# A change to a kernel

A Trainium2 kernel in raw Bass. Each change is traced through the code before it is run; then its result is given, and at the end why.

## The inputs

From the reference program:

~~~python
D_MODEL = 1024
BATCH = 1
SEQ = 2048
DEPTH = 1
DEC_BATCH = 8
DEC_SEQ = 8
PAST_LEN = 2048
PAGE_SIZE = 128
HEAD_DIM = 64
MIX_WIDTH = D_MODEL
A_WIDTH = 3 * MIX_WIDTH // 8
A_HEADS = A_WIDTH // HEAD_DIM
B_WIDTH = 3 * MIX_WIDTH // 8
B_HEADS = B_WIDTH // HEAD_DIM
B_KV_HEADS = B_HEADS // 3
B_KV_WIDTH = B_KV_HEADS * HEAD_DIM
C_WIDTH = MIX_WIDTH - A_WIDTH - B_WIDTH
A_PATTERNS = ((128, 1), (512, 4), (2048, 16))
A_MAX_WINDOW = 2048
B_WINDOW = 128
CONV_WIDTH = 3
FF_DIM = 4 * D_MODEL
NUM_BUCKETS = 32
MAX_DISTANCE = 2048
BLOCK = 128
EPS = 1e-6
SCALE = 1.0 / math.sqrt(HEAD_DIM)
_IN_SIZES = (A_WIDTH, A_WIDTH, A_WIDTH, B_WIDTH, B_KV_WIDTH, B_KV_WIDTH, C_WIDTH, C_WIDTH, C_WIDTH)
IN_WIDTH = sum(_IN_SIZES)
IN_SPLITS = tuple(int(s) for s in np.cumsum(_IN_SIZES)[:-1])
kernel_name = 'hybrid_dilated_swa_conv_decoder_step'
_drawn_inputs = setup_inputs
def setup_inputs(seed: int = 0) -> dict:
    key = jax.random.key(seed)
    ks = jax.random.split(key, 20)
    f32 = jnp.float32
    buf_a = min(A_MAX_WINDOW, PAST_LEN)
    buf_b = min(B_WINDOW, PAST_LEN)
    def nrm(k, shape, s=1.0):
        return s * jax.random.normal(k, shape, f32)
    return {
        'x_prompt': nrm(ks[0], (BATCH, SEQ, D_MODEL)),
        'x_sample': nrm(ks[1], (DEC_BATCH, DEC_SEQ, D_MODEL)),
        'cache_a_k': nrm(ks[2], (DEPTH, DEC_BATCH, buf_a, A_HEADS, HEAD_DIM)),
        'cache_a_v': nrm(ks[3], (DEPTH, DEC_BATCH, buf_a, A_HEADS, HEAD_DIM)),
        'cache_b_k': nrm(ks[4], (DEPTH, DEC_BATCH, buf_b, B_KV_HEADS, HEAD_DIM)),
        'cache_b_v': nrm(ks[5], (DEPTH, DEC_BATCH, buf_b, B_KV_HEADS, HEAD_DIM)),
        'state_conv': nrm(ks[6], (DEPTH, DEC_BATCH, CONV_WIDTH - 1, C_WIDTH)),
        'w_in': nrm(ks[7], (DEPTH, D_MODEL, IN_WIDTH), D_MODEL ** -0.5),
        'w_out': nrm(ks[8], (DEPTH, MIX_WIDTH, D_MODEL), MIX_WIDTH ** -0.5),
        'conv_w': nrm(ks[9], (DEPTH, CONV_WIDTH, C_WIDTH), 0.5),
        'b_sinks': nrm(ks[10], (DEPTH, B_HEADS)),
        'rel_bias': nrm(ks[11], (NUM_BUCKETS, A_HEADS + B_HEADS), 0.5),
        'g_mix_pre': 1.0 + nrm(ks[12], (DEPTH, D_MODEL), 0.1),
        'g_mix_post': 1.0 + nrm(ks[13], (DEPTH, D_MODEL), 0.1),
        'w_up': nrm(ks[14], (DEPTH, D_MODEL, FF_DIM), D_MODEL ** -0.5),
        'w_down': nrm(ks[15], (DEPTH, FF_DIM, D_MODEL), FF_DIM ** -0.5),
        'g_mlp_pre': 1.0 + nrm(ks[16], (DEPTH, D_MODEL), 0.1),
        'g_mlp_post': 1.0 + nrm(ks[17], (DEPTH, D_MODEL), 0.1),
    }
def setup_inputs(seed=0):
    import zlib
    import numpy as np
    out = dict(_drawn_inputs(seed))
    spreads = {}
    factors = {}
    for name, (base, spread) in spreads.items():
        noise = np.random.default_rng([zlib.crc32(name.encode()), seed]).standard_normal(out[name].shape)
        drawn = base * np.exp(spread * noise) if base else spread * noise
        out[name] = __import__('jax').numpy.asarray(drawn.astype(out[name].dtype))
    for name, factor in factors.items():
        out[name] = (out[name] * factor).astype(out[name].dtype)
    return out
~~~

## The kernel

This version passes the check below. Parts that the changes do not touch are left out, as marked.

~~~python
from contextlib import ExitStack
import math
import numpy as np
import concourse.bass as bass
from concourse import mybir
F32 = mybir.dt.float32
F32R = mybir.dt.float32r
ALU = mybir.AluOpType
ACT = mybir.ActivationFunctionType
AX = mybir.AxisListType.X
P = 128
D = 1024
SEQ = 2048
DEC_B, DEC_T = 8, 8
DEC = DEC_B * DEC_T
TOK = SEQ + DEC
TILES = SEQ // P
HD = 64
AH, BH, KVH = 6, 6, 2
AW = AH * HD
BW = BH * HD
KVW = KVH * HD
CW = D - AW - BW
PAST = 2048
BWIN = 128
IN_W = 3 * AW + BW + 2 * KVW + 3 * CW
FBLK = IN_W // P
DBLK = D // P
# ... lines 29 to 32 left out
BUCKETS = 32
# ... lines 34 to 38 left out
    engine.nop(nofuse=True)
def f32(ap):
    return ap.bitcast(F32)
class Phase:
# ... lines 43 to 50 left out
    def sb(self, name, shape, dt=F32):
        return self.ctx.enter_context(self.nc.sbuf_tensor(f"{self.name}_{name}", shape, dt))
    def banks(self, name, n):
        return [self.ctx.enter_context(self.nc.psum_tensor(f"{self.name}_{name}{i}", [P, 512], F32)) for i in range(n)]
    def sem(self, name):
        self.semaphores.append(self.nc.alloc_semaphore(f"{self.name}_{name}"))
        return self.semaphores[-1]
    def sems(self, name, n):
        return [self.sem(f"{name}{i}") for i in range(n)]
    def block(self):
        return self.ctx.enter_context(self.nc.Block())
def copy_cache(engine, cache, out, b, pieces, done):
    rows, width = cache.shape[2], cache.shape[3] * cache.shape[4]
    cache, out = (a.rearrange("l b t h e -> (l b) (t h e)") for a in (cache, out))
    frm = cache[:, DEC_T * width:].rearrange("b (x n) -> b x n", x=pieces)
    to = out[:, 0:(rows - DEC_T) * width].rearrange("b (x n) -> b x n", x=pieces)
    engine.dma_start(to[b], frm[b]).then_inc(done, 16)
REACH = PAST + 2 * DEC_T
# ... lines 69 to 72 left out
PART_W = HD + 2
def project(nc, d):
    ORDER = (CC0, CX0, CB0, CC0 + 1, CX0 + 1, CB0 + 1, BK0, BV0, AK0, AK0 + 1, AK0 + 2, AV0, AV0 + 1, AV0 + 2,
             BQ0, BQ0 + 1, BQ0 + 2, AQ0, AQ0 + 1, AQ0 + 2)
# ... lines 77 to 84 stand in the diff
    NCHUNK = len(SOURCES)
# ... lines 86 to 91 stand in the diff
        return ORDER[i] in (AQ0, AQ0 + 1, AQ0 + 2, BQ0, BQ0 + 1, BQ0 + 2)
    def is_key(i):
        return ORDER[i] in (AK0, AK0 + 1, AK0 + 2, BK0)
    def kept(i):
        return is_query(i) or is_key(i)
    def stores_before(i):
        return sum(kept(x) for x in range(i % 2, i, 2))
    def row_chunks(v):
        return ((15, 1), (16, 1)) if v == 0 else ((0, 4), (4, 4), (8, 4), (12, 4), (16, 1))
    def rows_before(v):
        return sum(len(row_chunks(x)) for x in range(v))
    NROWS = rows_before(KV_BLOCKS)
    def kv_col(v):
        return (2 * AW, 2 * AW + KVW, 0, P, 2 * P, AW, AW + P, AW + 2 * P)[v]
    def row_dmas(x):
        v = max(y for y in range(KV_BLOCKS) if rows_before(y) <= x)
        t0, n = row_chunks(v)[x - rows_before(v)]
        return 2 if v == 1 and t0 == 12 else 1
    def rows_out_before(x):
        return 16 * sum(row_dmas(y) for y in range(x % ROWS, x, ROWS))
    with Phase(nc, "pj") as ph:
# ... lines 113 to 121 stand in the diff
        w_hi = ph.sb("w_hi", [P, 2, DBLK, P], F32R)
        w_lo = ph.sb("w_lo", [P, 2, DBLK, P], F32R)
        proj = ph.sb("proj", [P, 2, TOK])
# ... lines 125 to 139 stand in the diff
        ends_rows = rows[0:2 + 2 * DEC_B, 0, 0:CW]
        const_in = ph.sem("const_in")
        gain_in = ph.sem("gain_in")
        table_in = ph.sem("table_in")
        state_in = ph.sem("state_in")
        hot_in = ph.sems("hot_in", 2)
        table_ones = ph.sem("table_ones")
        source_mm = ph.sem("source_mm")
        source_sb = ph.sem("source_sb")
        source_out = ph.sems("source_out", 2)
# ... lines 150 to 162 stand in the diff
        w_in = ph.sems("w_in", 2)
# ... lines 164 to 171 stand in the diff
        rows_out = ph.sems("rows_out", ROWS)
        u_ready = ph.sem("u_ready")
        conv_step = ph.sem("conv_step")
# ... lines 175 to 179 left out
        new_out = ph.sem("new_out")
        xp = d["x_prompt"].rearrange("b (n p) c -> (b n) p c", p=P)
        xs = d["x_sample"].rearrange("b t c -> (b t) c")
        wv = d["w_in"].rearrange("l (k p) (f m) -> (l f) p k m", p=P, m=P)
        hot = {"far_exact": d["c_bucket_a"], "near": d["c_bucket_near"], "far": d["c_bucket_far"]}
        source = {"far_exact": d["source"], "near": d["source_near"], "far": d["source_far"]}
# ... lines 186 to 194 stand in the diff
                engine.wait_ge(u_ready, 1 + (ORDER[b] - CC0))
            elif ORDER[b] in (CX0, CX0 + 1):
                engine.wait_ge(u_ready, 1 + (ORDER[b] - CX0))
            elif ORDER[b] in (CB0, CB0 + 1):
                engine.wait_ge(conv_done, 1 + (ORDER[b] - CB0))
            if KV_FIRST <= b < KV_FIRST + KV_BLOCKS:
# ... lines 201 to 222 stand in the diff
                    s, col = y % ROWS, kv_col(v)
                    sp.wait_ge(rows_ready, y + 1)
                    at = rows[:, s, 0:n * P].rearrange("p (n c) -> p n c", c=P)
                    if t0 == TILES:
                        sp.dma_start(d["kv"][SEQ:, col:col + P], rows[0:DEC, s, 0:P]).then_inc(rows_out[s], 16)
                        continue
                    if v == 0:
                        sp.dma_start(d["o_b_k_p"].rearrange("l b t h e -> (l b t) (h e)"), rows[:, s, 0:P]).then_inc(rows_out[s], 16)
                        continue
                    to = (d["kv"] if v == 1 else (d["o_a_k_p"] if v < 5 else d["o_a_v_p"]).rearrange(
                        "l b t h e -> (l b t) (h e)"))
                    c0 = col if v == 1 else col % AW
# ... lines 235 to 249 stand in the diff
                if 1 <= i <= FBLK and kept(i - 1):
# ... lines 251 to 296 stand in the diff
                    pe.wait_ge(w_lo_ready, i + 1)
# ... lines 298 to 307 stand in the diff
                    pe.matmul(acc[g][:, 0:n], w_hi[:, i % 2, k, :], h_hi[:, k, cols], start=(k == 0), stop=False)
                    pe.matmul(acc[g][:, 0:n], w_hi[:, i % 2, k, :], h_lo[:, k, cols], start=False, stop=False)
                    last = pe.matmul(acc[g][:, 0:n], w_lo[:, i % 2, k, :], h_hi[:, k, cols], start=False, stop=(k == DBLK - 1))
                last.then_inc(acc_ready, 1)
            def turn_rows(v, c):
                y = rows_before(v) + c
# ... lines 314 to 321 stand in the diff
                    pe.wait_ge(ends_copied, 1)
                for j in range(n):
                    t = t0 + j
# ... lines 325 to 334 stand in the diff
            last.then_inc(state_turned, 1)
            def source_chunk(q):
                what, _, n = SOURCES[q]
                m = source_heads(what)
                pe.wait_ge(hot_in[q % 2], 16 * (q // 2 + 1))
# ... lines 340 to 350 stand in the diff
                    if last_tile(g) == t - 1 and g < NG - 1:
# ... lines 352 to 358 stand in the diff
                    product(i, g)
                    v = i - 1 - KV_FIRST
                    if 0 <= v < KV_BLOCKS and g < len(row_chunks(v)):
# ... lines 362 to 367 stand in the diff
        @block.scalar
        def _(act):
            act.dma_start(table[0:BUCKETS, :], d["rel_bias"]).then_inc(table_in, 16)
            act.dma_start(state[0:2 * DEC_B, :], d["state_conv"].rearrange("l b j c -> (l b j) c")).then_inc(state_in, 16)
            act.dma_start(state[2 * DEC_B:, :], d["conv_w"].rearrange("l j c -> (l j) c")).then_inc(state_in, 16)
            def load_hot(q):
                what, c0, n = SOURCES[q]
                if q >= 2:
                    act.wait_ge(source_mm, q - 1)
                act.dma_start(rows[0:BUCKETS + 1, q % 2, 0:n], hot[what][:, c0:c0 + n]).then_inc(hot_in[q % 2], 16)
            def store_source(q):
                what, c0, n = SOURCES[q]
                m = source_heads(what)
# ... lines 381 to 394 stand in the diff
                    z = 2 * t + half
                    act.wait_ge(turned_ready, z + 1)
# ... lines 397 to 413 stand in the diff
                act.wait_ge(rows_turned, y + 1)
                if y < ROWS:
                    act.wait_ge(conv_out, 64)
                else:
                    act.wait_ge(rows_out[y % ROWS], rows_out_before(y))
                m = rows_of(t0)
                nc.scalar.copy(rows[0:m, y % ROWS, 0:n * P], turned[y % 3][0:m, 0:n * P]).then_inc(rows_ready, 1)
# ... lines 421 to 441 stand in the diff
                if ORDER[i - 1] in (CB0, CB0 + 1):
                    c = ORDER[i - 1] - CB0
                    act.wait_ge(conv_done, c + 1)
                    act.dma_start(d["oct"][c], conv).then_inc(conv_out, 16)
                if i == KV_FIRST:
                    act.wait_ge(ends_turned, 1)
                    for s in range(2):
                        act.wait_ge(source_out[s], 16 * (NCHUNK // 2))
                    nc.scalar.copy(ends_rows, turned[0][0:2 + 2 * DEC_B, 0:CW]).then_inc(ends_copied, 1)
                    act.wait_ge(ends_copied, 1)
# ... lines 452 to 459 stand in the diff
            act.wait_ge(conv_out, 64)
# ... lines 461 to 480 stand in the diff
                    z = 2 * t + half
                    dve.wait_ge(hi_ready, z + 1)
                    src = turned[z % 3][:, :].rearrange("p (k m) -> p k m", m=P)
                    at = (slice(None), slice(4 * half, 4 * half + 4), slice(t * P, t * P + n))
                    nc.vector.tensor_tensor(h_lo[at], src[:, :, 0:n], f32(h_hi[at]), ALU.subtract).then_inc(lo_ready, 1)
            def copy_source(q):
# ... lines 487 to 491 left out
                nc.vector.tensor_copy(rows[0:m, 2 + q % 2, 0:n], acc[4 - q % 2][0:m, 0:n]).then_inc(source_sb, 1)
            def split_lo(i):
                dve.wait_ge(w_hi_ready, i + 1)
                nc.vector.tensor_tensor(w_lo[:, i % 2, :, :], w[:, i % 2, :, :], f32(w_hi[:, i % 2, :, :]),
# ... lines 496 to 513 stand in the diff
                c = ORDER[i] - CX0
                cc, cx = proj[:, (i - 1) % 2, :], proj[:, i % 2, :]
                whole(i)
                if c == 0:
                    dve.wait_ge(turned_ready, 2 * XT)
# ... lines 519 to 524 left out
                nc.vector.tensor_tensor(u[:, 2:], cc[:, 0:SEQ], cx[:, 0:SEQ], ALU.mult).then_inc(conv_step, 1)
                nc.vector.tensor_tensor(u_dec[:, :, 2:], by_batch(cc[:, SEQ:]), by_batch(cx[:, SEQ:]), ALU.mult).then_inc(u_ready, 1)
                dve.wait_ge(u_ready, c + 1)
                dve.wait_ge(conv_step, steps + 3)
                nc.vector.tensor_copy(ends[:, c, 0:2], u[:, SEQ:]).then_inc(ends_ready, 1)
                nc.vector.tensor_copy(ends[:, c, 2:].rearrange("p (b j) -> p b j", j=2), u_dec[:, :, DEC_T:]).then_inc(ends_ready, 1)
                for j in range(3):
                    if j:
                        dve.wait_ge(conv_step, steps + 3 + 2 * j)
                    for to, frm in ((conv[:, 0:SEQ], u[:, j:j + SEQ]), (by_batch(conv[:, SEQ:]), u_dec[:, :, j:j + DEC_T])):
                        if j == 0:
                            nc.vector.tensor_scalar(to, frm, taps[:, c, j:j + 1], None, ALU.mult).then_inc(conv_step, 1)
                        else:
                            nc.vector.scalar_tensor_tensor(to, frm, taps[:, c, j:j + 1], to, ALU.mult, ALU.add).then_inc(conv_step, 1)
            def gate(i):
                c = ORDER[i] - CB0
# ... lines 541 to 559 stand in the diff
                if ORDER[i] in (CB0, CB0 + 1):
                    gate(i)
def bucket_rows(distance, window_counts):
# ... lines 563 to 566 left out
    rows = np.zeros((BUCKETS + 1, len(distance)), np.float32)
    count = window_counts(distance)
    seen = count > 0
    rows[bucket[seen], np.nonzero(seen)[0]] = 1.0
    rows[BUCKETS] = np.where(seen, np.log(np.maximum(count, 1).astype(np.float32)), np.float32(MASKED))
    return rows
def a_counts(distance):
    return sum(((distance >= 0) & (distance <= w) & (distance % s == 0)).astype(np.int32)
               for w, s in ((128, 1), (512, 4), (2048, 16)))
def far_counts(distance):
    return sum(((distance >= 0) & (distance <= w) & (distance % s == 0)).astype(np.int32) for w, s in ((512, 4), (2048, 16)))
def b_counts(distance):
    return ((distance >= 0) & (distance <= BWIN)).astype(np.int32)
def attend(nc, d, keep, early):
# ... lines 581 to 583 left out
    GROUPS, RES = 4, 4
    VW = HD + 1
# ... lines 586 to 603 left out
        at = r * GROUPS * P
# ... lines 605 to 622 left out
    RAW = 3
# ... lines 624 to 630 left out
    with Phase(nc, "at") as ph:
        ident = keep.ident
# ... lines 633 to 653 left out
        ones_ready = ph.sem("ones_ready")
        raw_in = ph.sems("raw_in", RAW)
        raw_used = ph.sem("raw_used")
        far_ready = ph.sem("far_ready")
        start_in = ph.sems("start_in", len(PIECES))
        hi_ready = ph.sem("hi_ready")
        near_in = ph.sems("near_in", 2)
        far_in = ph.sems("far_in", 2)
        bias_near_in = ph.sems("bias_near_in", 2)
        bias_far_in = ph.sems("bias_far_in", 2)
# ... lines 664 to 666 left out
        turned = ph.sem("turned")
# ... lines 668 to 670 left out
        stored = ph.sems("stored", STAGES)
        cache_out = ph.sem("cache_out")
        pt_rows = d["pt"].rearrange("f p t -> (f p) t")
        PW = 3 * AH * (VW + 1)
        block = ph.block()
        @block.sync
        def _(sp):
            def load_raw(x, piece=0):
# ... lines 679 to 686 left out
                for half in range(2):
                    to = raw[half * HD:(half + 1) * HD, x % RAW, :]
                    if x < 2:
                        c = PIECES[x + 2 * piece][1]
                        sp.dma_start(to[:, c], pt_rows[row:row + HD, c]).then_inc(start_in[x + 2 * piece], 16)
                    else:
                        sp.dma_start(to, pt_rows[row:row + HD, 0:SEQ]).then_inc(raw_in[x % RAW], 16)
# ... lines 694 to 698 left out
                    frm = bass.AP(d["kv"].tensor, 2 * AW + KVW + h * HD, [[D, P], [P * D, TILES], [1, HD]])
# ... lines 700 to 716 left out
            def store(j):
# ... lines 718 to 720 left out
                if what == "near":
                    to = bass.AP(d["part"].tensor, at, [[PW, P], [P * PW, TILES], [1, VW + 1]])
                    sp.dma_start(to, stage[:, j % STAGES, :, :]).then_inc(stored[j % STAGES], 16)
                else:
                    for g in range(GROUPS):
                        to = bass.AP(d["part"].tensor, g * 4 * P * PW + at, [[RES * PW, P], [PW, RES], [1, VW + 1]])
                        sp.dma_start(to, stage[:, j % STAGES, 4 * g:4 * g + 4, :]).then_inc(stored[j % STAGES], 16)
# ... lines 728 to 738 left out
            sp.dma_start(ident[:], d["c_ident"]).then_inc(keep.ident_in, 16)
# ... lines 740 to 767 left out
        def _(pool):
            nc.gpsimd.memset(v_near[:, :, :, HD:VW], 1.0).then_inc(ones_ready, 1)
            nc.gpsimd.memset(v_far[:, :, :, HD:VW], 1.0).then_inc(ones_ready, 1)
# ... lines 771 to 810 left out
        def _(pe):
# ... lines 812 to 836 left out
            def turn(n):
                tiles = UNITS[n][1]
                pe.wait_ge(exped, n + 1)
                if n >= T_BANKS:
                    pe.wait_ge(t_copied, n - T_BANKS + 1)
                for c in range(0, sum(tile["n"] for tile in tiles), P):
                    last = pe.transpose(turn_ps[n % T_BANKS][:, c:c + P], prob[:, n % PROBS, c:c + P], ident[:])
                last.then_inc(turned, 1)
# ... lines 845 to 865 left out
            pe.wait_ge(ones_ready, 2)
# ... lines 867 to 953 left out
PROMPT_TILES = 4
# ... lines 955 to 960 left out
        self.ident = ph.sb("ident", [P, P])
# ... lines 962 to 1007 left out
def load_conv(engine, d, m, g, j, t0, n):
    to = m.mixed(g)[:, j, AW + BW:AW + BW + 2 * n].rearrange("p (c t) -> p c t", c=2)
# ... lines 1010 to 1061 left out
def out_and_mlp(nc, d, early):
    SPANS = ((0, 512), (512, 512), (1024, 512), (1536, 576))
    NG = len(SPANS)
    GT = max(n for _, n in SPANS)
# ... lines 1066 to 1069 left out
    HALF = D // HALVES
# ... lines 1071 to 1073 left out
    RAW, SPLIT, AHEAD = RAW_SLOTS, 3, 2
# ... lines 1075 to 1077 left out
    MIX_BLOCKS = (AW + BW) // P
# ... lines 1079 to 1154 left out
    RES = [(what, g, j) for what, g in (("x", 0), ("x", 1), ("x1", 0), ("x", 2), ("x1", 1), ("x", 3), ("x1", 2), ("x1", 3))
           for j in range(len(tiles(g)))]
    def tile_of(g, j):
        return sum(len(tiles(y)) for y in range(g)) + j
# ... lines 1159 to 1169 left out
    NV = len(NORMS)
    with Phase(nc, "ml") as ph:
        eps = ph.sb("eps", [P, 1])
        gain = ph.sb("gain", [P, D])
# ... lines 1174 to 1177 left out
        ident, hx, y, raw, raw_in = early.ident, early.hx, early.y, early.raw, early.raw_in
# ... lines 1179 to 1186 left out
        square = ph.sb("square", [P, D])
        sumsq = ph.sb("sumsq", [P, NV])
        rms = ph.sb("rms", [P, NV])
        rstd = ph.sb("rstd", [P, NV])
        up_ps = ph.banks("up", UP_BANKS)
        y_ps = ph.banks("y", Y_BANKS)
        const_in = ph.sem("const_in")
        gain_in = ph.sem("gain_in")
# ... lines 1195 to 1210 left out
        squared = ph.sem("squared")
        rms_ready = ph.sem("rms_ready")
# ... lines 1213 to 1225 left out
        xp = d["x_prompt"].rearrange("b t c -> (b t) c")
        xs = d["x_sample"].rearrange("b t c -> (b t) c")
# ... lines 1228 to 1282 left out
        def _(pool):
# ... lines 1284 to 1293 left out
            def split_lo(n):
                pool.wait_ge(w_hi_ready, n + 1)
                nc.gpsimd.tensor_tensor(split_of(w_lo, n), raw_of(n), f32(split_of(w_hi, n)),
                                        ALU.subtract).then_inc(w_lo_ready, 1)
# ... lines 1298 to 1430 left out
        def _(act):
            def split_hi(n):
                act.wait_ge(raw_in[n // 2 % RAW], 16 * (n // 2 // RAW + 1))
                if n >= SPLIT:
                    wait_used(act, n - SPLIT)
                nc.scalar.copy(split_of(w_hi, n), raw_of(n)).then_inc(w_hi_ready, 1)
            def hi_mix(step):
# ... lines 1438 to 1441 left out
                if k == SAMPLES:
                    to = a_hi[:, 0:MIX_BLOCKS, GT - DEC:GT]
# ... lines 1444 to 1446 left out
            def hi_conv(g):
# ... lines 1448 to 1450 left out
                for c in range(2):
                    col = AW + BW + c * P
                    to = halves(g)[0][:, MIX_BLOCKS + c, 0:PROMPT_TILES * P].rearrange("p (j t) -> p j t", t=P)
# ... lines 1454 to 1492 left out
            def rms_of(which, g, j, src):
                v, m = NORMS.index((which, g, j)), tiles(g)[j][1]
                act.wait_ge(squared, v)
                nc.scalar.activation(square[0:m, :], src, ACT.Square, scale=D ** -0.5,
                                     accum_out=sumsq[0:m, v:v + 1]).then_inc(squared, 1)
# ... lines 1498 to 1581 left out
        def _(dve):
# ... lines 1583 to 1626 left out
            def add_y(step):
# ... lines 1628 to 1630 left out
                for j, (t0, m) in enumerate(tiles(g)):
                    q = FIRST_Q[step] + j
                    to = into[0:m, j, half * HALF:(half + 1) * HALF]
# ... lines 1634 to 1657 left out
            def scale(which, g, j, to, frm, by):
# ... lines 1659 to 1727 left out
        self.ident = ph.sb("ident", [P, P])
        self.ident_in = ph.sem("ident_in")
        self.minus_sink = ph.sb("minus_sink", [QH, 1])
        self.bias = ph.sb("bias", [P, A_KEYS + B_KEYS])
# ... lines 1732 to 1740 left out
        self.const_in = ph.sem("const_in")
# ... lines 1742 to 1753 left out
def load_decode_bias(sp, d, keep, bias_rows, q):
    rows = slice(q * AH, (q + 1) * AH)
# ... lines 1756 to 1781 left out
def decode(nc, d, keep, early):
# ... lines 1783 to 1786 left out
    CHUNK_COLS = ((0, 512), (512, 512), (1024, A_KEYS - 1024), (A_KEYS, B_KEYS))
# ... lines 1788 to 1792 left out
    with Phase(nc, "de") as ph:
        ident = keep.ident
# ... lines 1795 to 1806 left out
        rows = ph.sb("rows", [DEC_T, 2, AW + BW])
# ... lines 1808 to 1831 left out
        rows_out = ph.sems("rows_out", 2)
# ... lines 1833 to 2050 left out
            def invert(b):
                s, at = b % 2, NORM * b
                dve.wait_ge(exped, 2 * (b + 1))
                nc.vector.tensor_copy(total[RIGHT, s, :], total[LEFT, s, :]).then_inc(norm_step, 1)
                dve.wait_ge(norm_step, at + 1)
                nc.vector.reciprocal(inverse[BOTH, :], total[BOTH, s, :]).then_inc(norm_step, 1)
                dve.wait_ge(norm_step, at + 2)
                if b:
                    dve.wait_ge(picked, 2 * b)
                for i in range(2):
                    nc.vector.tensor_scalar(picked_by[BOTH, i, :], keep.pick[BOTH, :], inverse[BOTH, i:i + 1], None, ALU.mult).then_inc(norm_step, 1)
# ... lines 2062 to 2092 left out
    scale = np.ones((P, FBLK), np.float32)
# ... lines 2094 to 2140 left out
    for name, shape in _OUTS:
# ... lines 2142 to 2145 left out
~~~

## The check

Each version is built for the chip and then run in the instruction-level simulator with its race detector on. The run must end, and the outputs must be finite and agree with the reference within bounds. A version can fail by a data race, a semaphore race, a deadlock, NaN or inf, wrong values, a read of memory that it has not written, or a refusal by the build. The simulator fills memory that was never written with NaN and refuses most reads of bytes that still belong to an earlier tile.

## Change 1, to the kernel above

~~~diff
--- before.py
+++ after.py
@@ -77,8 +77,10 @@
     KV_FIRST, KV_BLOCKS = 6, 8
     COLS = ((0, 424), (424, 424), (848, 424), (1272, 424), (1696, 416))
     NG = len(COLS)
-    ACT_G, DVE_G = (0, 2, 4), (1, 3)
     XT = TILES + 1
+    X_SLOTS = 8
+    SPREAD = 4
+    NSPREAD = -(-XT // SPREAD)
     ROWS = 4
     SOURCES = ([("far_exact", c, min(512, REACH - c)) for c in range(0, REACH, 512)] + [("near", 0, NEAR_COLS)] +
                [("far", c, FAR_COLS // 2) for c in (0, FAR_COLS // 2)])
@@ -86,6 +88,13 @@
     assert sorted(ORDER) == list(range(FBLK)) and COLS[-1][0] + COLS[-1][1] == TOK
     def rows_of(t):
         return DEC if t == TILES else P
+    def squared_by_act(t):
+        return t % 2 == 0
+    def squares_before(t):
+        return sum(squared_by_act(y) == squared_by_act(t) for y in range(t))
+    ACT_SQUARES = sum(squared_by_act(t) for t in range(XT))
+    def spread_chunk(c):
+        return (c * SPREAD * P, SPREAD * P) if c < NSPREAD - 1 else (SEQ, DEC)
     def last_tile(g):
         return -(-(COLS[g][0] + COLS[g][1]) // P) - 1
     def is_query(i):
@@ -113,9 +122,11 @@
         ident = ph.sb("ident", [P, P])
         scale = ph.sb("scale", [P, FBLK])
         eps = ph.sb("eps", [P, 1])
-        sumsq = ph.sb("sumsq", [P, 2])
-        rms = ph.sb("rms", [P, 2])
-        rstd = ph.sb("rstd", [P, 2])
+        gain = ph.sb("gain", [P, DBLK])
+        mean = ph.sb("mean", [P, XT])
+        rms = ph.sb("rms", [P, XT])
+        rstd = ph.sb("rstd", [P, XT])
+        rstd_of = ph.sb("rstd_of", [P, TOK])
         h_hi = ph.sb("h_hi", [P, DBLK, TOK], F32R)
         h_lo = ph.sb("h_lo", [P, DBLK, TOK], F32R)
         w = ph.sb("w", [P, 2, DBLK, P])
@@ -125,15 +136,15 @@
         work = ph.sb("work", [P, 4352])
         rows = ph.sb("rows", [P, ROWS, 512])
         table = ph.sb("table", [BUCKETS + 1, AH + BH])
-        state = ph.sb("state", [2 * DEC_B + 3, CW])
         taps = ph.sb("taps", [P, 2, 3])
         past = ph.sb("past", [P, 2, DEC_B, 2])
         ends = ph.sb("ends", [P, 2, 2 + 2 * DEC_B])
         acc = ph.banks("acc", NG)
         turned = ph.banks("turned", 3)
-        gain = proj[:, 1, 0:D]
-        x = work[:, 0:2 * D].rearrange("p (s c) -> p s c", s=2)
-        xn = work[:, 2 * D:4 * D].rearrange("p (s c) -> p s c", s=2)
+        diag = work[:, 0:SPREAD * P * NSPREAD]
+        ones = work[:, 4 * D:4 * D + P]
+        state = rows[0:2 * DEC_B + 3, 2, 0:CW]
+        gain_rows = rows[0:DBLK, 3, 0:P]
         u = work[:, 0:SEQ + 2]
         conv = work[:, SEQ + 2:SEQ + 2 + TOK]
         u_dec = work[:, SEQ + 2 + TOK:SEQ + 2 + TOK + DEC_B * (DEC_T + 2)].rearrange("p (b t) -> p b t", b=DEC_B)
@@ -150,13 +161,20 @@
         spread_out = ph.sem("spread_out")
         state_turned = ph.sem("state_turned")
         state_ready = ph.sem("state_ready")
-        x_in = ph.sems("x_in", 2)
-        squared = ph.sem("squared")
+        x_in = ph.sems("x_in", XT)
+        mean_filled = ph.sem("mean_filled")
+        act_squared = ph.sem("act_squared")
+        dve_squared = ph.sem("dve_squared")
         eps_ready = ph.sem("eps_ready")
+        ones_ready = ph.sem("ones_ready")
         rms_ready = ph.sem("rms_ready")
-        xg_ready = ph.sem("xg_ready")
         rstd_ready = ph.sem("rstd_ready")
-        xn_ready = ph.sem("xn_ready")
+        diag_ready = ph.sem("diag_ready")
+        spread_ready = ph.sem("spread_ready")
+        rstd_spread = ph.sem("rstd_spread")
+        gain_ready = ph.sem("gain_ready")
+        scale_in = ph.sem("scale_in")
+        w_scaled = ph.sem("w_scaled")
         turned_ready = ph.sem("turned_ready")
         hi_ready = ph.sem("hi_ready")
         lo_ready = ph.sem("lo_ready")
@@ -164,8 +182,7 @@
         w_hi_ready = ph.sem("w_hi_ready")
         w_lo_ready = ph.sem("w_lo_ready")
         acc_ready = ph.sem("acc_ready")
-        even_out = ph.sem("even_out")
-        odd_out = ph.sem("odd_out")
+        acc_out = ph.sem("acc_out")
         stored = ph.sems("stored", 2)
         rows_turned = ph.sem("rows_turned")
         rows_ready = ph.sem("rows_ready")
@@ -186,9 +203,14 @@
         def source_heads(what):
             return AH + BH if what == "near" else AH
         block = ph.block()
+        def x_of(t):
+            y = t % X_SLOTS
+            at = work[:, y * D:(y + 1) * D] if y < 4 else proj[:, (y - 4) // 2, (y - 4) % 2 * D:((y - 4) % 2 + 1) * D]
+            return at[0:rows_of(t), :]
+        def wait_squared(engine, t):
+            engine.wait_ge(act_squared if squared_by_act(t) else dve_squared, squares_before(t) + 1)
         def wait_slot_free(engine, i):
             if i < 2:
-                engine.wait_ge(xg_ready, XT)
                 return
             b = i - 2
             if ORDER[b] in (CC0, CC0 + 1):
@@ -201,22 +223,27 @@
                 engine.wait_ge(rows_turned, rows_before(b - KV_FIRST + 1))
             if kept(b):
                 engine.wait_ge(stored[i % 2], 16 * stores_before(i))
+        def load_x(engine, t):
+            if t >= X_SLOTS:
+                engine.wait_ge(turned_ready, 2 * (t - X_SLOTS + 1))
+                wait_squared(engine, t - X_SLOTS)
+            engine.dma_start(x_of(t), xs if t == TILES else xp[t]).then_inc(x_in[t], 16)
         @block.sync
         def _(sp):
-            def load_x(t):
-                if t >= 2:
-                    sp.wait_ge(squared, t - 1)
-                    sp.wait_ge(xg_ready, t - 1)
-                n = rows_of(t)
-                sp.dma_start(x[0:n, t % 2, :], xs if t == TILES else xp[t]).then_inc(x_in[t % 2], 16)
             def load_w(i):
                 if i >= 2:
                     sp.wait_ge(w_lo_ready, i - 1)
                 sp.dma_start(w[:, i % 2, :, :], wv[ORDER[i]]).then_inc(w_in[i % 2], 16)
             def store(i):
-                sp.wait_ge(even_out, (i + 1) * len(ACT_G))
-                sp.wait_ge(odd_out, (i + 1) * len(DVE_G))
+                sp.wait_ge(acc_out, (i + 1) * NG)
                 sp.dma_start(d["pt"][ORDER[i]], proj[:, i % 2, :]).then_inc(stored[i % 2], 16)
+            def store_new():
+                for s in range(ROWS):
+                    sp.wait_ge(rows_out[s], rows_out_before(NROWS + (s - NROWS) % ROWS))
+                for out, c0, wd, n in ((d["o_a_k_s"], 0, AW, PAST), (d["o_a_v_s"], AW, AW, PAST),
+                                       (d["o_b_k_s"], 2 * AW, KVW, BWIN), (d["o_b_v_s"], 2 * AW + KVW, KVW, BWIN)):
+                    dst = out[0].rearrange("b t h e -> b t (h e)")[:, n - DEC_T:n, :]
+                    sp.dma_start(dst, d["kv"][SEQ:, c0:c0 + wd].rearrange("(b t) c -> b t c", t=DEC_T)).then_inc(new_out, 16)
             def store_rows(v):
                 for c, (t0, n) in enumerate(row_chunks(v)):
                     y = rows_before(v) + c
@@ -235,15 +262,16 @@
                     sp.dma_start(to[t0 * P:(t0 + n) * P, c0:c0 + P].rearrange("(n p) c -> p n c", p=P), at).then_inc(rows_out[s], 16)
                     if v == 1 and t0 == 12:
                         sp.dma_start(d["o_b_v_p"].rearrange("l b t h e -> (l b t) (h e)"), rows[:, s, 3 * P:4 * P]).then_inc(rows_out[s], 16)
-            load_x(0)
-            sp.dma_start(gain, d["g_mix_pre"].partition_broadcast(P)).then_inc(gain_in, 16)
-            load_x(1)
             sp.dma_start(ident[:], d["c_ident"]).then_inc(const_in, 16)
-            sp.dma_start(scale[:], d["c_scale"]).then_inc(const_in, 16)
+            load_x(sp, 0)
+            load_x(sp, 2)
             load_w(0)
-            load_w(1)
-            for t in range(2, XT):
-                load_x(t)
+            sp.dma_start(gain_rows, d["g_mix_pre"].rearrange("l (k p) -> (l k) p", p=P)).then_inc(gain_in, 16)
+            for t in range(4, XT, 2):
+                load_x(sp, t)
+                if t == 10:
+                    load_w(1)
+            sp.dma_start(scale[:], d["c_scale"]).then_inc(scale_in, 16)
             for i in range(FBLK + 2):
                 if i + 2 < FBLK:
                     load_w(i + 2)
@@ -251,46 +279,47 @@
                     store(i - 1)
                 if KV_FIRST <= i - 2 < KV_FIRST + KV_BLOCKS:
                     store_rows(i - 2 - KV_FIRST)
+                if i == KV_FIRST + KV_BLOCKS + 2:
+                    store_new()
             for s in range(2):
                 sp.wait_ge(stored[s], 16 * stores_before(FBLK + s))
-            for s in range(ROWS):
-                sp.wait_ge(rows_out[s], rows_out_before(NROWS + (s - NROWS) % ROWS))
-            for out, c0, wd, n in ((d["o_a_k_s"], 0, AW, PAST), (d["o_a_v_s"], AW, AW, PAST),
-                                   (d["o_b_k_s"], 2 * AW, KVW, BWIN), (d["o_b_v_s"], 2 * AW + KVW, KVW, BWIN)):
-                dst = out[0].rearrange("b t h e -> b t (h e)")[:, n - DEC_T:n, :]
-                sp.dma_start(dst, d["kv"][SEQ:, c0:c0 + wd].rearrange("(b t) c -> b t c", t=DEC_T)).then_inc(new_out, 16)
             sp.wait_ge(new_out, 64)
         @block.gpsimd
         def _(pool):
-            def scale_gain(t):
-                n = rows_of(t)
-                if t == 0:
-                    pool.wait_ge(gain_in, 16)
-                pool.wait_ge(x_in[t % 2], 16 * (t // 2 + 1))
-                if t >= 2:
-                    pool.wait_ge(turned_ready, 2 * (t - 1))
-                nc.gpsimd.tensor_tensor(xn[0:n, t % 2, :], x[0:n, t % 2, :], gain[0:n, :], ALU.mult).then_inc(xg_ready, 1)
-            for t in range(XT):
-                scale_gain(t)
+            nc.gpsimd.memset(ones[:], 1.0).then_inc(ones_ready, 1)
+            for t in range(1, XT, 2):
+                load_x(pool, t)
+            def scale_weights(i):
+                pool.wait_ge(w_in[i % 2], 16 * (i // 2 + 1))
+                if i == 0:
+                    pool.wait_ge(gain_ready, 1)
+                nc.gpsimd.tensor_tensor(w[:, i % 2, :, :], w[:, i % 2, :, :], gain[:].unsqueeze(2).to_broadcast([P, DBLK, P]),
+                                        ALU.mult).then_inc(w_scaled, 1)
+            for i in range(4):
+                scale_weights(i)
             for s in range(2):
                 pool.wait_ge(source_out[s], 16 * (NCHUNK // 2))
             for what, cols in (("near", NEAR_COLS), ("far", FAR_COLS)):
                 for h in range(source_heads(what)):
                     frm = bass.AP(source[what].tensor, h * cols, [[0, P], [1, cols]])
                     pool.dma_start(d[f"spread_{what}"][h], frm).then_inc(spread_out, 16)
+            for i in range(4, FBLK):
+                scale_weights(i)
             pool.wait_ge(spread_out, 16 * (2 * AH + BH))
         @block.tensor
         def _(pe):
             def turn(t):
                 n = rows_of(t)
-                pe.wait_ge(xn_ready, t + 1)
+                pe.wait_ge(x_in[t], 16)
+                if t == 0:
+                    pe.wait_ge(const_in, 16)
                 for half in range(2):
                     z = 2 * t + half
                     if z >= 3:
                         pe.wait_ge(lo_ready, z - 2)
                     for j in range(4):
                         k = 4 * half + j
-                        last = pe.transpose(turned[z % 3][:, j * P:j * P + n], xn[0:n, t % 2, k * P:(k + 1) * P], ident[0:n, 0:n])
+                        last = pe.transpose(turned[z % 3][:, j * P:j * P + n], x_of(t)[:, k * P:(k + 1) * P], ident[0:n, 0:n])
                     last.then_inc(turned_ready, 1)
             def product(i, g):
                 if g == 0:
@@ -298,10 +327,7 @@
                 if i == 0:
                     pe.wait_ge(lo_ready, 2 * (last_tile(g) + 1))
                 else:
-                    if g % 2:
-                        pe.wait_ge(odd_out, (i - 1) * len(DVE_G) + g // 2 + 1)
-                    else:
-                        pe.wait_ge(even_out, (i - 1) * len(ACT_G) + g // 2 + 1)
+                    pe.wait_ge(acc_out, (i - 1) * NG + g + 1)
                 c0, n = COLS[g]
                 cols = slice(c0, c0 + n)
                 for k in range(DBLK):
@@ -314,8 +340,7 @@
                 t0, n = row_chunks(v)[c]
                 i = KV_FIRST + v
                 if c == 0:
-                    pe.wait_ge(even_out, (i + 1) * len(ACT_G))
-                    pe.wait_ge(odd_out, (i + 1) * len(DVE_G))
+                    pe.wait_ge(acc_out, (i + 1) * NG)
                 if y >= 3:
                     pe.wait_ge(rows_ready, y - 2)
                 else:
@@ -325,10 +350,24 @@
                     m = rows_of(t)
                     last = pe.transpose(turned[y % 3][0:m, j * P:(j + 1) * P], proj[:, i % 2, t * P:t * P + m], ident[:, :])
                 last.then_inc(rows_turned, 1)
-            pe.wait_ge(const_in, 32)
+            def spread(c):
+                z = 2 * XT + c
+                if c < 3:
+                    pe.wait_ge(lo_ready, z - 2)
+                else:
+                    pe.wait_ge(rstd_spread, c - 2)
+                pe.wait_ge(diag_ready, c + 1)
+                pe.wait_ge(ones_ready, 1)
+                n = spread_chunk(c)[1]
+                m = min(n, P)
+                pe.matmul(turned[z % 3][:, 0:n], ones[0:m, :], diag[0:m, c * SPREAD * P:c * SPREAD * P + n],
+                          start=True, stop=True).then_inc(spread_ready, 1)
+            turn(0)
             pe.wait_ge(table_in, 16)
             pe.wait_ge(table_ones, 1)
             pe.wait_ge(state_in, 32)
+            pe.wait_ge(gain_in, 16)
+            pe.transpose(acc[3][:, 64:64 + DBLK], gain_rows, ident[0:DBLK, 0:DBLK])
             for c in range(2):
                 last = pe.transpose(acc[3][:, c * 32:c * 32 + 2 * DEC_B + 3], state[:, c * P:(c + 1) * P],
                                     ident[0:2 * DEC_B + 3, 0:2 * DEC_B + 3])
@@ -340,11 +379,13 @@
                 if q >= 2:
                     pe.wait_ge(source_sb, q - 1)
                 if q == 1:
+                    pe.wait_ge(gain_ready, 1)
                     pe.wait_ge(state_ready, 2)
                 pe.matmul(acc[4 - q % 2][0:m, 0:n], table[:, 0:m],
                           rows[0:BUCKETS + 1, q % 2, 0:n], start=True, stop=True).then_inc(source_mm, 1)
             for t in range(XT):
-                turn(t)
+                if t:
+                    turn(t)
                 if t < NCHUNK:
                     source_chunk(t)
                 for g in range(NG):
@@ -352,7 +393,8 @@
                         if g == 3:
                             pe.wait_ge(source_sb, NCHUNK)
                         product(0, g)
-            pe.wait_ge(source_sb, NCHUNK)
+            for c in range(NSPREAD):
+                spread(c)
             product(0, NG - 1)
             for i in range(1, FBLK):
                 for g in range(NG):
@@ -362,6 +404,7 @@
                         turn_rows(v, g)
                 if i == KV_FIRST - 1:
                     pe.wait_ge(ends_ready, 4)
+                    pe.wait_ge(rstd_spread, NSPREAD)
                     for c in range(2):
                         last = pe.transpose(turned[0][0:2 + 2 * DEC_B, c * P:(c + 1) * P], ends[:, c, :], ident[:, :])
                     last.then_inc(ends_turned, 1)
@@ -381,14 +424,12 @@
                 act.wait_ge(source_sb, q + 1)
                 act.dma_start(source[what][:, c0:c0 + n], rows[0:m, 2 + q % 2, 0:n]).then_inc(source_out[q % 2], 16)
             def square(t):
-                n, s = rows_of(t), t % 2
-                act.wait_ge(x_in[s], 16 * (t // 2 + 1))
-                act.wait_ge(squared, t)
-                if t >= 2:
-                    act.wait_ge(rstd_ready, t - 1)
-                nc.scalar.activation(proj[0:n, 0, 0:D], x[0:n, s, :], ACT.Square, scale=D ** -0.5, accum_out=sumsq[0:n, s:s + 1]).then_inc(squared, 1)
-                act.wait_ge(squared, t + 1)
-                nc.scalar.activation(rms[0:n, s:s + 1], sumsq[0:n, s:s + 1], ACT.Sqrt, bias=eps[0:n, :]).then_inc(rms_ready, 1)
+                n = rows_of(t)
+                act.wait_ge(x_in[t], 16)
+                act.wait_ge(act_squared, squares_before(t))
+                act.wait_ge(mean_filled, 1)
+                nc.scalar.activation(rstd_of[0:n, 0:D], x_of(t), ACT.Square, scale=D ** -0.5,
+                                     accum_out=mean[0:n, t:t + 1]).then_inc(act_squared, 1)
             def hi_tile(t):
                 n = rows_of(t)
                 for half in range(2):
@@ -397,17 +438,14 @@
                     src = turned[z % 3][:, :].rearrange("p (k m) -> p k m", m=P)
                     nc.scalar.copy(h_hi[:, 4 * half:4 * half + 4, t * P:t * P + n], src[:, :, 0:n]).then_inc(hi_ready, 1)
             def split_hi(i):
-                act.wait_ge(w_in[i % 2], 16 * (i // 2 + 1))
+                act.wait_ge(w_scaled, i + 1)
                 if i >= 2:
                     act.wait_ge(acc_ready, (i - 1) * NG)
                 nc.scalar.copy(w_hi[:, i % 2, :, :], w[:, i % 2, :, :]).then_inc(w_hi_ready, 1)
-            def evict(i, g):
-                act.wait_ge(acc_ready, i * NG + g + 1)
-                if g == 0:
-                    wait_slot_free(act, i)
-                c0, n = COLS[g]
-                f = ORDER[i]
-                nc.scalar.activation(proj[:, i % 2, c0:c0 + n], acc[g][:, 0:n], ACT.Copy, scale=scale[:, f:f + 1]).then_inc(even_out, 1)
+            def copy_spread(c):
+                c0, n = spread_chunk(c)
+                act.wait_ge(spread_ready, c + 1)
+                nc.scalar.copy(rstd_of[:, c0:c0 + n], turned[(2 * XT + c) % 3][:, 0:n]).then_inc(rstd_spread, 1)
             def copy_rows(v, c):
                 y = rows_before(v) + c
                 t0, n = row_chunks(v)[c]
@@ -421,21 +459,21 @@
             load_hot(0)
             load_hot(1)
             act.wait_ge(eps_ready, 1)
-            square(0)
             for t in range(XT):
-                if t + 1 < XT:
-                    square(t + 1)
+                if squared_by_act(t):
+                    square(t)
                 hi_tile(t)
                 if 2 <= t + 2 < NCHUNK:
                     load_hot(t + 2)
                 if t < NCHUNK:
                     store_source(t)
-                if t == 1:
-                    act.wait_ge(const_in, 32)
-                    split_hi(0)
-                if t == 2:
-                    split_hi(1)
-            act.wait_ge(squared, XT)
+                if t == 2 or t == 10:
+                    split_hi(t // 10)
+            act.wait_ge(act_squared, ACT_SQUARES)
+            act.wait_ge(dve_squared, XT - ACT_SQUARES)
+            nc.scalar.activation(rms[:], mean[:], ACT.Sqrt, bias=eps[:]).then_inc(rms_ready, 1)
+            for c in range(NSPREAD):
+                copy_spread(c)
             for i in range(FBLK):
                 if i >= 1 and i + 1 < FBLK:
                     split_hi(i + 1)
@@ -452,8 +490,6 @@
                     act.dma_start(d["o_conv_p"].rearrange("l b j c -> (l b j) c"), ends_rows[0:2, :]).then_inc(conv_out, 16)
                     act.dma_start(d["o_conv_s"].rearrange("l b j c -> (l b j) c"), ends_rows[2:, :]).then_inc(conv_out, 16)
                 for g in range(NG):
-                    if g in ACT_G:
-                        evict(i, g)
                     v = i - 1 - KV_FIRST
                     if 0 <= v < KV_BLOCKS and g < len(row_chunks(v)):
                         copy_rows(v, g)
@@ -461,20 +497,32 @@
         @block.vector
         def _(dve):
             nc.vector.memset(eps[:], EPS).then_inc(eps_ready, 1)
+            nc.vector.memset(mean[:], 1.0).then_inc(mean_filled, 1)
             nc.vector.memset(table[BUCKETS:BUCKETS + 1, :], 1.0).then_inc(table_ones, 1)
             dve.wait_ge(state_turned, 1)
             turned_state = acc[3][:, 0:64].rearrange("p (c x) -> p c x", c=2)
+            nc.vector.tensor_copy(gain[:], acc[3][:, 64:64 + DBLK]).then_inc(gain_ready, 1)
             nc.vector.tensor_copy(taps[:], turned_state[:, :, 2 * DEC_B:2 * DEC_B + 3]).then_inc(state_ready, 1)
             nc.vector.tensor_copy(past[:].rearrange("p c b j -> p c (b j)"), turned_state[:, :, 0:2 * DEC_B]).then_inc(state_ready, 1)
-            def normalise(t):
-                n, s = rows_of(t), t % 2
-                dve.wait_ge(rms_ready, t + 1)
-                if t >= 2:
-                    dve.wait_ge(xn_ready, t - 1)
-                nc.vector.reciprocal(rstd[0:n, s:s + 1], rms[0:n, s:s + 1]).then_inc(rstd_ready, 1)
-                dve.wait_ge(rstd_ready, t + 1)
-                dve.wait_ge(xg_ready, t + 1)
-                nc.vector.tensor_scalar(xn[0:n, s, :], xn[0:n, s, :], rstd[0:n, s:s + 1], None, ALU.mult).then_inc(xn_ready, 1)
+            def square(t):
+                n = rows_of(t)
+                dve.wait_ge(x_in[t], 16)
+                dve.wait_ge(mean_filled, 1)
+                dve.wait_ge(dve_squared, squares_before(t))
+                nc.vector.tensor_tensor_reduce(rstd_of[0:n, D:2 * D], x_of(t), x_of(t), 1.0 / D, 0.0,
+                                               ALU.mult, ALU.add, mean[0:n, t:t + 1]).then_inc(dve_squared, 1)
+            def invert():
+                dve.wait_ge(rms_ready, 1)
+                nc.vector.reciprocal(rstd[:], rms[:]).then_inc(rstd_ready, 1)
+                dve.wait_ge(rstd_ready, 1)
+                dve.wait_ge(turned_ready, 2 * XT)
+                for c in range(NSPREAD):
+                    n = spread_chunk(c)[1]
+                    m = min(n, P)
+                    to = diag[0:m, c * SPREAD * P:c * SPREAD * P + n].rearrange("p (t m) -> p t m", m=m)
+                    shape = [m, n // m, m]
+                    by = rstd[0:m, c * SPREAD:c * SPREAD + n // m].unsqueeze(2).to_broadcast(shape)
+                    nc.vector.tensor_tensor(to, ident[0:m, 0:m].unsqueeze(1).to_broadcast(shape), by, ALU.mult).then_inc(diag_ready, 1)
             def lo_tile(t):
                 n = rows_of(t)
                 for half in range(2):
@@ -496,18 +544,19 @@
                                         ALU.subtract).then_inc(w_lo_ready, 1)
             def evict(i, g):
                 dve.wait_ge(acc_ready, i * NG + g + 1)
-                if g == DVE_G[0]:
+                if g == 0:
                     wait_slot_free(dve, i)
-                    if i == 0:
-                        dve.wait_ge(squared, XT)
-                    if i == 1:
-                        dve.wait_ge(xg_ready, XT)
                 c0, n = COLS[g]
                 f = ORDER[i]
-                nc.vector.tensor_scalar(proj[:, i % 2, c0:c0 + n], acc[g][:, 0:n], scale[:, f:f + 1], None, ALU.mult).then_inc(odd_out, 1)
+                if i == 0:
+                    dve.wait_ge(rstd_spread, NSPREAD if g == NG - 1 else -(-(c0 + n) // (SPREAD * P)))
+                    dve.wait_ge(scale_in, 16)
+                if i == 0 and g == 0:
+                    dve.wait_ge(const_in, 16)
+                nc.vector.scalar_tensor_tensor(proj[:, i % 2, c0:c0 + n], acc[g][:, 0:n], scale[:, f:f + 1], rstd_of[:, c0:c0 + n],
+                                               ALU.mult, ALU.mult).then_inc(acc_out, 1)
             def whole(i):
-                dve.wait_ge(even_out, (i + 1) * len(ACT_G))
-                dve.wait_ge(odd_out, (i + 1) * len(DVE_G))
+                dve.wait_ge(acc_out, (i + 1) * NG)
             def by_batch(ap):
                 return ap.rearrange("p (b t) -> p b t", b=DEC_B)
             def convolve(i):
@@ -541,19 +590,19 @@
                 whole(i)
                 dve.wait_ge(conv_step, 9 * (c + 1))
                 nc.vector.tensor_tensor(conv, conv, proj[:, i % 2, :], ALU.mult).then_inc(conv_done, 1)
-            normalise(0)
             for t in range(XT):
-                if t + 1 < XT:
-                    normalise(t + 1)
+                if not squared_by_act(t):
+                    square(t)
                 lo_tile(t)
                 if t < NCHUNK:
                     copy_source(t)
-                if t == 1 or t == 2:
-                    split_lo(t - 1)
+                if t == 2 or t == 10:
+                    split_lo(t // 10)
+            invert()
             for i in range(FBLK):
                 if i >= 1 and i + 1 < FBLK:
                     split_lo(i + 1)
-                for g in DVE_G:
+                for g in range(NG):
                     evict(i, g)
                 if ORDER[i] in (CX0, CX0 + 1):
                     convolve(i)
~~~

### Trace

1. The hunks in diff order.
 - Constants: X_SLOTS=8, SPREAD=4, NSPREAD=ceil(17/4)=5; ACT_G/DVE_G go.
 - Helpers: even tiles are squared by ACT (ACT_SQUARES=9), odd by DVE (8); `spread_chunk`.
 - SBUF: adds `gain`, `mean` and `rstd_of` [P,2112], and widens `rms` and `rstd` to [P,XT]. `state` and `gain_rows` become views of rows slots 2 and 3; `diag` and `ones` become views of `work`.
 - Semaphores: 17 `x_in`, `mean_filled`, `act_squared`, `dve_squared`, `w_scaled`, `acc_out`, `scale_in` and others.
 - x slots: four in `work`, four in `proj`; the shared `load_x` takes an engine.
 - SP: loads even tiles, w(0), gain rows, w(1) after tile 10, scale; `store_new` is moved.
 - Pool: memset of `ones`, odd loads, `scale_weights`, spread DMAs.
 - PE: transposes raw x and gain, adds `spread`, and uses `acc_out`.
 - ACT: even squares, `split_hi` at t=2 and t=10, one Sqrt, `copy_spread`.
 - DVE: odd squares, `invert`, all evictions, `split_lo` at t=2 and t=10.

2. Space, in bytes per partition. h_hi and h_lo take 135168; w, w_hi and w_lo 24576; proj 16896; work 17408; rows 8192; rstd_of 8448. That is 210688. ident 512, scale 80, eps 4, gain 32, mean/rms/rstd 204, table 48, taps 24, past 128 and ends 144 bring it to 211864. The Trainium skill's SBUF page gives about 208 KiB usable, 212992. There are about 1,000 bytes left, enough for 32-byte rounding of a dozen small tensors. It fits, narrowly.

3. Do the views collide? x slots in work cover columns 0..4095 and `ones` covers 4096..4223, so they are disjoint. `diag` covers 0..2559 and is written after `dve.wait_ge(turned_ready, 2 * XT)`. That wait follows PE reads of every tile, but the squares also read x. ACT's squares and DVE's precede `rms_ready`, which ACT issues after `act_squared` 9 and `dve_squared` 8. This closes. `state` in rows slot 2 and `gain_rows` in slot 3 are overwritten by `copy_source`, after DVE has passed `state_turned` 1. PE matmuls complete in order, as the tensor page says, so all three transposes are finished by then.

4. PSUM. The gain transpose writes acc[3] columns 64..71, [8,128] to [128,8] with identity [8,8]. Chunk q=1 reuses acc[3] behind `gain_ready` 1 and `state_ready` 2. Spread chunks have z=34..38, banks 1,2,0,1,2. Waits are lo_ready 32,33,34, then rstd_spread 1,2, each matching the bank's previous reader. acc[4] for product(0,4) is covered by the `source_sb` NCHUNK wait at g=3.

5. Statistics. `mean` is memset to 1.0, so tile 16's partitions 64..127 stay finite. Scratch `rstd_of[:, 0:D]` belongs to ACT and `[:, D:2*D]` to DVE, each with a wait on its own earlier square. `tensor_tensor_reduce` receives fp32 SBUF operands starting in one quadrant; its argument semantics are not printed, and the Trainium skill does not say.

6. Slot reuse on the queues. `load_x(engine, t)` for t >= 8 waits for `turned_ready >= 2*(t-7)` and for the square of tile t-8. On SP:
 - tile 8: turned 2, act_squared 1.
 - tile 10: turned 6, act_squared 2 (square of tile 2).
 - `load_w(1)` follows; `load_w(0)` went before any waiting load.
 On Pool:
 - tiles 1,3,5,7: no wait.
 - tile 9: turned 4, dve_squared 1 (square of tile 1).
 - tile 11: turned 8, dve_squared `squares_before(3)+1` = 2, the square of tile 3.
 - tile 13: turned 12, dve_squared 3.
 - tile 15: turned 16, dve_squared 4.
 Only after all of these does `for i in range(4): scale_weights(i)` begin.

7. Who needs `w_scaled` early? ACT has `if t == 2 or t == 10: split_hi(t // 10)`. At t=2 this is split_hi(0), starting with `act.wait_ge(w_scaled, i + 1)`, value 1. Only `scale_weights(0)` on Pool can supply it. DVE at t=2 runs split_lo(0), which starts with `dve.wait_ge(w_hi_ready, i + 1)`, value 1, incremented only by ACT's split_hi(0).

8. Can Pool reach scale_weights(0) while ACT and DVE stand there? DVE order:
 - t=0: lo_tile(0), copy_source(0).
 - t=1: square(1), giving dve_squared=1; lo_tile(1), copy_source(1).
 - t=2: lo_tile(2), copy_source(2), split_lo(0).
 - t=3: square(3), giving dve_squared=2.
 Pool passes tile 9 with turned_ready 4 and dve_squared 1.
 For tile 11, turned_ready 8 needs z=6 and z=7, hence lo_ready 4 and 5. lo_tile(2) brings lo_ready to 6, so that half is met. The other half, dve_squared 2, is not: square(3) lies behind split_lo(0) in DVE's program.

9. Is there another source that breaks the wait? `dve_squared` is incremented only in DVE's `square`, and odd tiles never go to ACT. `w_scaled` is incremented only in `scale_weights`. The `pool.wait_ge` calls are issued before it in the same queue, and a queue's later instructions do not pass a blocked wait. The cycle is: Pool load_x(11) waits for DVE square(3); DVE split_lo(0) waits for ACT split_hi(0); ACT waits for Pool scale_weights(0); Pool is still at load_x(11). No timing choice avoids it. PE then stops too: product(0,0) at t=4 needs w_lo_ready 1.

10. Could something fail sooner in the executed prefix? Tiles 0..7 load into distinct slots with their own semaphores. Tile 9 reuses slot 1 behind both of its readers. Pool's `ones` touches nothing used yet, and PE's turn(0) waits for `const_in` 16 and `x_in[0]`. Source chunks 0..2 keep their previous waits. `scale_in` is queued behind SP's loads, and its reader lies after the stop. No race or unwritten read appears there.

11. Remaining places, briefly. For evict(0, g), the rstd_spread thresholds are ceil(424/512)=1, 2, 3, 4 and then 5, matching the columns read. `store_new` at i=16 follows store_rows of the last block (v=7, issued at i=15), so its row waits can be met. These are sound but are never reached.

12. Weighing: the stop at Pool's tile 11 load is certain on every schedule and comes before any output is complete. A refusal of `tensor_tensor_reduce` or of the narrow SBUF fit is only possible. The forecast is a deadlock among Pool, DVE and ACT, at dve_squared=1 with 2 awaited and w_scaled=0 with 1 awaited.

Verdict before the run: it deadlocks (chance of passing: 2 in 100).

### Result

The version deadlocked.

~~~text
DeadlockException: Deadlock detected!
simulate(): machine quiescent with 17 timeline(s) still parked — deadlock:
  Core 0: ACT waits for PL, PL waits for DVE, DVE waits for ACT.
  Core 0: ACT is stuck at I-3269 (TensorCopy, kernel.py:444): pj_w_scaled (Sem143) is 0 and must be >= 1. PL I-239 (TensorTensor, kernel.py:296) would add 1, but comes 7 instructions after I-230, where PL is stuck; 19 more instructions would add to it.
  Core 0: PL is stuck at I-230 (DMACopy, kernel.py:230): pj_dve_squared (Sem133) is 1 and must be >= 2. DVE I-24797 (ISA, k
~~~

## Trying a fix

Steps 6 to 9 found it: `pj_w_scaled` is 0 for ACT, `pj_dve_squared` is 1 of 2 for PL at tile 11's load. The repair issues `scale_weights(0)` before that load; SP's early `load_w(0)` already supplies its data. The message is cut in PL's entry.

~~~diff
--- before.py
+++ after.py
@@ -288,6 +288,4 @@
         def _(pool):
             nc.gpsimd.memset(ones[:], 1.0).then_inc(ones_ready, 1)
-            for t in range(1, XT, 2):
-                load_x(pool, t)
             def scale_weights(i):
                 pool.wait_ge(w_in[i % 2], 16 * (i // 2 + 1))
@@ -296,5 +294,9 @@
                 nc.gpsimd.tensor_tensor(w[:, i % 2, :, :], w[:, i % 2, :, :], gain[:].unsqueeze(2).to_broadcast([P, DBLK, P]),
                                         ALU.mult).then_inc(w_scaled, 1)
-            for i in range(4):
+            for t in range(1, XT, 2):
+                load_x(pool, t)
+                if t == 9:
+                    scale_weights(0)
+            for i in range(1, 4):
                 scale_weights(i)
             for s in range(2):
~~~

Tile 9 needs only `turned_ready` 4 and `dve_squared` 1, both reached before `split_hi(0)`. `gain_ready` depends on nothing later. Tile 15 needs `turned_ready` 16 and `dve_squared` 4, reached by t=7, so `scale_weights(1)` can serve ACT at t=10. Weight order and total count stay the same. The spread matmuls and the view `diag` have not been reached by the run, so a hidden fault there is the main risk. Chance of passing: 77 in 100.

The patched version passed the check.

The passing run confirms that `scale_weights(0)` ahead of tile 11's load breaks the cycle, and that the spread matmuls and reused views hold in the simulator; the patched version was not run on a chip. The patch cures the fault and keeps the change. It gives up some freedom: loads of tiles 11, 13 and 15 now stand behind `w_in[0]` and `gain_ready`. The scaling could also follow tile 7's load, Pool's last that waits for nothing.

## Why change 1 failed

The deciding rule comes from the code and the message: an increment that stands behind a blocked wait in its own engine's stream does not happen until that wait passes, and when the wait itself depends on that increment, through other engines here, it never happens.

Before the change there was no such cycle: SP loaded all x, and `split_hi` waited directly on `w_in`.

A chip would be expected to hang too: the Trainium skill's page on debugging hangs lists an unsatisfiable set of semaphore waits as a cause. Not run.

The trace in hindsight. The forecast was right, and by the real cause. Steps 6 to 9 decided it.

Step 9 is false in "PE then stops too: product(0,0) at t=4": `turn(4)` comes first. Its second half, z=9, waits for `lo_ready` 7, while DVE stopped after `lo_tile(2)` with `lo_ready` 6. The cycle does not depend on this.

The patched version settles the doubts of steps 2 and 5 for the build and simulator only: the same SBUF tensors and the same `tensor_tensor_reduce` remain and are accepted. Steps 4 and 11 also describe code that it keeps.

To carry over. When slot-reusing loads move onto a queue whose later instructions feed the engines that free those slots, follow each waiting load to the instruction that satisfies it, and check that nothing before that instruction needs work queued behind the load.
